# A change to a kernel

A Trainium2 kernel in Tile. Each change is traced through the code before it is run; then its result is given, and at the end why.

## The inputs

From the reference program:

~~~python
D_MODEL = 1024
BATCH = 1
SEQ = 1024
DEPTH = 1
PLE_DIM = 256
RMS_EPS = 1e-6
RWKV_HEADS = 8
RWKV_HEAD_DIM = 64
RWKV_WIDTH = RWKV_HEADS * RWKV_HEAD_DIM
DECAY_LORA = 64
AAA_LORA = 64
GATE_LORA = 128
GN_EPS = 64e-5
RWKV_COLS = 3 * RWKV_WIDTH + DECAY_LORA + AAA_LORA + GATE_LORA
DIFF_HEADS = 4
DIFF_HEAD_DIM = 64
DIFF_QK_WIDTH = DIFF_HEADS * 2 * DIFF_HEAD_DIM
DIFF_V_DIM = 2 * DIFF_HEAD_DIM
DIFF_V_WIDTH = DIFF_HEADS * DIFF_V_DIM
DIFF_COLS = 2 * DIFF_QK_WIDTH + DIFF_V_WIDTH
ROPE_THETA = 10000.0
Q_BLOCK = 128
GATE_COLS = 2 * D_MODEL
IN_COLS = RWKV_COLS + DIFF_COLS + GATE_COLS
N_GROUPS = 4
EXPERTS_PER_GROUP = 8
N_EXPERTS = N_GROUPS * EXPERTS_PER_GROUP
TOP_K = 2
EXPERT_FF = 512
ROW_BLOCK = 128
kernel_name = 'hybrid_rwkv7_diffattn_hmoe_block'
~~~

The reference program's inputs, by name, type and shape:

~~~text
x: float32 [1, 1024, 1024]
p: float32 [1, 1, 1024, 256]
norm_mix: float32 [1, 1024]
w_in: float32 [1, 1024, 5376]
rwkv_mu: float32 [1, 1792]
rwkv_w0: float32 [1, 512]
rwkv_w2: float32 [1, 64, 512]
rwkv_a0: float32 [1, 512]
rwkv_a2: float32 [1, 64, 512]
rwkv_g2: float32 [1, 128, 512]
rwkv_k_k: float32 [1, 512]
rwkv_k_a: float32 [1, 512]
rwkv_r_k: float32 [1, 8, 64]
rwkv_ln_w: float32 [1, 512]
rwkv_ln_b: float32 [1, 512]
q_norm: float32 [1, 64]
k_norm: float32 [1, 64]
lambda_q1: float32 [1, 64]
lambda_k1: float32 [1, 64]
lambda_q2: float32 [1, 64]
lambda_k2: float32 [1, 64]
subln_w: float32 [1, 128]
w_branch_rwkv: float32 [1, 512, 1024]
w_branch_diff: float32 [1, 512, 1024]
w_out: float32 [1, 1024, 1024]
norm_ffn: float32 [1, 1024]
w_group: float32 [1, 1024, 4]
b_group: float32 [1, 4]
w_expert_router: float32 [1, 1024, 32]
b_expert_router: float32 [1, 32]
w_gate: float32 [1, 32, 1024, 512]
w_up: float32 [1, 32, 1024, 512]
w_down: float32 [1, 32, 512, 1024]
norm_ple: float32 [1, 1024]
w_ple_gate: float32 [1, 1024, 1024]
w_ple_proj: float32 [1, 256, 1024]
~~~

## The kernel

This version passes the check below. Parts that the changes do not touch are left out, as marked.

~~~python
import math
from contextlib import ExitStack
from itertools import chain
import concourse.bass as bass
import concourse.tile as tile
from concourse import mybir
import concourse._compat as _compat
def _warn_once_fixed(msg, *args, **kwargs):
    pass
_compat.warn_once_per_call_stack = _warn_once_fixed
_compat.log.warn_once_per_call_stack = _warn_once_fixed
try:
    bass.log.warn_once_per_call_stack = _warn_once_fixed
except Exception:
    pass
F32 = mybir.dt.float32
F32R = mybir.dt.float32r
I32 = mybir.dt.int32
AF = mybir.ActivationFunctionType
OP = mybir.AluOpType
AX = mybir.AxisListType
PSUM = bass.MemoryType.PSUM
DRAM = bass.MemoryType.DRAM
S = 1024
D = 1024
NT = S // 128
KT = D // 128
W = 512
RC = 1792
DC = 1536
NH = 8
EPS = 1e-6
GN_EPS = 64e-5
NEG = -3.0e38
C0 = math.exp(-0.5)
LAM_INIT = 0.8 - 0.6
NE = 32
FF = 512
def bcast_rows(ap, n, parts=128, off=0):
    return bass.AP(tensor=ap.tensor, offset=ap.offset + off, ap=[[0, parts], [1, n]])
class Kern:
    def __init__(self, ctx, tc, A, out, dbg=None):
        self.ctx, self.tc, self.nc, self.A, self.out = ctx, tc, tc.nc, A, out
        self.dbg = dbg or {}
        self.ovat, self.npre = 17, 5
        self.flush = (self.ovat, NE - 1)
        self.pre, self.bigat = (0, 1, 1, 1, 1, 1, 2, 2), 1
        self.nearly, self.nhold = 0, 4
        self.w2seq = "sog sol sog l ogy l l l l"
        self.hv = 1
        self.atn, self.w1gap, self.w1n, self.fln = 2.6, 3, 1.5, 0.6
    def pool(self, name, bufs=1, space=None, ctx=None, side="left"):
        kw = {"reuse_waits": "tile", "side": side} if space is None else {"space": space}
        return (ctx or self.ctx).enter_context(self.tc.tile_pool(name=name, bufs=bufs, **kw))
    def mm3(self, ps, lh, ll, rh, rl, start, stop):
        mm = self.nc.tensor.matmul
        mm(ps, lh, rh, start=start, stop=False)
        mm(ps, lh, rl, start=False, stop=False)
        mm(ps, ll, rh, start=False, stop=stop)
    def split(self, hi, lo, src, scale=None, after=None):
        nc = self.nc
        if scale is None:
            a = nc.scalar.activation(hi, src, AF.Copy)
            b = nc.vector.tensor_tensor(lo, src, hi.bitcast(F32), op=OP.subtract)
            if after is not None:
                self.issue_after(a, after[0])
                self.issue_after(b, after[1])
        else:
            nc.scalar.activation(hi, src, AF.Copy, scale=scale)
            nc.vector.scalar_tensor_tensor(lo, src, scale, hi.bitcast(F32), op0=OP.mult, op1=OP.subtract)
    def rsqrt(self, pool, x, n, tag):
        nc = self.nc
        y = pool.tile([128, n], F32, name=tag + "y", tag=tag + "y")
        t = pool.tile([128, n], F32, name=tag + "t", tag=tag + "t")
        yi, xi = y.bitcast(I32), x.bitcast(I32)
        nc.vector.tensor_scalar(yi, xi, 1, None, op0=OP.arith_shift_right)
        nc.vector.tensor_scalar(yi, yi, -1.0, float(0x5F3759DF), op0=OP.mult, op1=OP.add)
        for _ in range(3):
            nc.vector.tensor_mul(t, y, y)
            nc.vector.scalar_tensor_tensor(t, t, -0.5, x, op0=OP.mult, op1=OP.mult)
            nc.vector.scalar_tensor_tensor(y, t, 1.5, y, op0=OP.add, op1=OP.mult)
        return y
    def consts(self):
        nc, A = self.nc, self.A
        cp = self.pool("consts")
        self.cp = cp
        jp = cp.tile([128, 128], F32, name="jp")
# ... lines 88 to 90 left out
        ident = cp.tile([128, 128], F32, name="ident")
        nc.vector.tensor_scalar(ident, jp, 0.0, None, op0=OP.is_equal)
        self.ident = ident
        self.mask = cp.tile([128, 512], F32, name="gmask")
        for b in range(4):
            nc.vector.tensor_scalar(self.mask[:, b * 128:(b + 1) * 128], jp, 0.0, None,
                                    op0=OP.is_ge if b % 2 else OP.is_gt)
    def wkv_consts(self, cp):
        nc, A = self.nc, self.A
        jp = self.jp
        pidx = cp.tile([128, 1], F32, name="pidx")
        nc.gpsimd.iota(pidx, pattern=[[0, 1]], base=0, channel_multiplier=1,
                       allow_small_or_imprecise_dtypes=True)
        self.ht = cp.tile([128, 2], F32, name="ht")
        nc.vector.tensor_scalar(self.ht[:, 0:1], pidx, 64.0, -C0, op0=OP.is_ge, op1=OP.mult)
        nc.vector.tensor_scalar(self.ht[:, 1:2], pidx, 64.0, -C0, op0=OP.is_lt, op1=OP.mult)
        self.tmat = cp.tile([128, 128], F32, name="tmat")
        nc.vector.tensor_scalar(self.tmat, self.mask[:, 128:256], -C0, None, op0=OP.mult)
        nc.vector.tensor_scalar(self.tmat, self.tmat, self.ht[:, 1:2], None, op0=OP.subtract)
        self.mu = cp.tile([128, RC], F32, name="mu")
        nc.sync.dma_start(self.mu, bcast_rows(A["rwkv_mu"], RC))
        self.wa0 = cp.tile([128, 2 * W], F32, name="wa0")
# ... lines 113 to 115 left out
        self.wa2 = cp.tile([128, W], F32, name="wa2")
        nc.sync.dma_start(self.wa2[:64], A["rwkv_w2"][0])
        nc.sync.dma_start(self.wa2[64:], A["rwkv_a2"][0])
        self.g2 = cp.tile([128, W], F32, name="g2")
        nc.sync.dma_start(self.g2, A["rwkv_g2"][0])
    def wkv_rows(self, cp, names):
        for nm in names:
            t = cp.tile([128, W], F32, name=nm)
            self.nc.sync.dma_start(t, bcast_rows(self.A["rwkv_" + nm], W))
            setattr(self, nm, t)
    def stage_a(self, q, mid):
        nc, A = self.nc, self.A
        nm = q.tile([128, D], F32, name="nmix")
        xs = []
        ss = q.tile([128, NT], F32, name="xss")
        sq = q.tile([128, D], F32, name="xsq")
        for t in range(NT):
            x = q.tile([128, D], F32, name=f"xt{t}")
# ... lines 134 to 148 left out
    def transpose_split(self, src, hi, lo, n, off):
        nc = self.nc
        for b in range(0, n, 4):
            ps = self.ps.tile([128, 4, 128], F32, name="tp", tag="sb"[b // 4], bufs=3)
            for i in range(4):
                nc.tensor.transpose(ps[:, i, :], src[:, (b + i) * 128:(b + i + 1) * 128], self.ident)
            self.split(hi[:, b:b + 4, off:off + 128], lo[:, b:b + 4, off:off + 128], ps)
    def load_w(self, src, c0, n):
        nc = self.nc
        hi = self.wp.tile([128, KT, 256], F32R, name="whi", bufs=2)
        lo = self.wp.tile([128, KT, 256], F32R, name="wlo", bufs=2)
        for b in range(2):
            raw = self.wp.tile([128, KT // 2, 256], F32, name="wraw", bufs=1)
            ks = slice(4 * b, 4 * b + 4)
            nc.sync.dma_start(raw, src[b * 512:(b + 1) * 512, c0:c0 + n].rearrange("(k p) n -> p k n", p=128))
            self.split(hi[:, ks], lo[:, ks], raw)
        return hi, lo
    def inproj_tok(self, w, dst, row0, dcol):
        nc = self.nc
        hi, lo = w
        for t2 in range(NT // 2):
            ps = self.ps.tile([128, 2, 256], F32, name="pj", tag="a", bufs=2)
# ... lines 171 to 177 left out
            ev = self.wp.tile([128, 2, 256], F32, name="pjev", bufs=2)
# ... lines 179 to 182 left out
    def rwkv_setup(self):
        nc = self.nc
        q = self.wk
        self.ln_w = q.tile([128, W], F32, name="ln_w")
        nc.sync.dma_start(self.ln_w, bcast_rows(self.A["rwkv_ln_w"], W))
        self.Sb = []
        for i in range(2):
            s = q.tile([128, 4, 128], F32, name=f"S{i}", tag=f"S{i}", bufs=1)
# ... lines 191 to 193 left out
        for i in range(2):
            if i == 0:
                a = q.tile([128, NH, 128], F32, name=f"Xd{i}", tag=f"Xd{i}", bufs=1)
                nc.gpsimd.memset(a, 0.0)
                self.Xd.append(a)
            b = q.tile([128, NH, 128], F32, name=f"XT{i}", tag=f"XT{i}", bufs=1)
            nc.gpsimd.memset(b, 0.0)
            self.XdT.append(b)
    def rwkv_prep(self, c):
        nc, q = self.nc, self.wq
        T = lambda n, shape, bufs=1: q.tile(shape, F32, name=n, tag=n, bufs=bufs)
        R = lambda n: q.tile([128, W], F32, name=n, tag="row", bufs=self.rowb)
        P = T(f"P{c % 2}", [128, RC], 1)
        nc.sync.dma_start(P, self.prd[c * 128 + 1:c * 128 + 129, :])
        Q = T("Q", [128, RC], 1)
# ... lines 209 to 219 left out
        pl = self.ps.tile([128, 512], F32, name="pl", tag="b", bufs=3)
# ... lines 221 to 226 left out
        for i in range(2):
            pu = self.ps.tile([128, W], F32, name="pu", tag="s", bufs=3)
# ... lines 229 to 231 left out
        nc.scalar.activation(ua, ua, AF.Tanh, scale=0.5)
        nc.vector.tensor_scalar(ua, ua, 0.5, 0.5, op0=OP.mult, op1=OP.add)
        sg, a = ua[:, 0, :], ua[:, 1, :]
        pg = self.ps.tile([128, W], F32, name="pg", tag="s", bufs=3)
# ... lines 236 to 239 left out
        pc = self.ps.tile([128, W], F32, name="pc", tag="s", bufs=3)
# ... lines 241 to 245 left out
        nc.scalar.activation(iv, pc, AF.Exp, scale=-1.0)
        nc.vector.scalar_tensor_tensor(ee, sg, C0, pc, op0=OP.mult, op1=OP.add)
        nc.scalar.activation(ee, ee, AF.Exp)
        pt = self.ps.tile([128, 4, 2], F32, name="pt", tag="s", bufs=3)
# ... lines 250 to 267 left out
        be = R("be")
        ka = R("ka")
        nc.gpsimd.tensor_tensor(be, kk, a, op=OP.mult)
# ... lines 271 to 285 left out
        AR = T("AR", [128, 4, 2, 128])
        BK = T("BK", [128, 4, 2, 128])
        n = 0
        for dst, srcs in ((AR, (al, rh)), (BK, (be, ka))):
            for half in range(2):
                ps = self.ps.tile([128, 2, 2, 128], F32, name="ptr", tag="b", bufs=3)
# ... lines 292 to 301 left out
        LT = T("LT", [128, NH, 128])
        for hb in range(2):
            ps = self.ps.tile([128, 4, 128], F32, name="pLT", tag="b", bufs=3)
# ... lines 305 to 317 left out
    def rwkv_gram(self, c, R):
        nc, q = self.nc, self.wk
        T = lambda n, shape, bufs=1: q.tile(shape, F32, name=n, tag=n, bufs=bufs)
        AR = T("AR", [128, 4, 2, 128], 2)
        BK = T("BK", [128, 4, 2, 128], 1)
# ... lines 323 to 328 left out
        XT = T("LT", [128, NH, 128], 1)
        nc.sync.dma_start(XT, self.sp["LT"][c])
        G = T("G", [128, NH, 3, 128], self.gb)
# ... lines 332 to 334 left out
        for h in range(NH):
# ... lines 336 to 338 left out
            ps = self.ps.tile([128, 3, 128], F32, name="pG", tag="s", bufs=3)
# ... lines 340 to 344 left out
    def rwkv_inv(self, c4, q, tag, bufs):
        nc = self.nc
        T = lambda n, shape, bufs=1: q.tile(shape, F32, name=n, tag=n, bufs=bufs)
        cs = slice(4 * c4, 4 * c4 + 4)
        big = lambda: T(tag, [128, 2, W], bufs).rearrange("p a n -> p (a n)").rearrange("p (i j) -> p i j", i=32)
        L = big()
        nc.sync.dma_start(L, self.ld[cs].rearrange("c h b s t -> (c h b) s t"))
        X = big()
# ... lines 353 to 366 left out
    def rwkv_levels(self, c, R):
        nc, q = self.nc, self.wk
        T = lambda n, shape, bufs=1: q.tile(shape, F32, name=n, tag=n, bufs=bufs)
        LT = R["LT"]
# ... lines 371 to 376 left out
        mm = nc.tensor.matmul
        Q = T("Q32", [128, NH, 32])
        ps = self.ps.tile([128, NH, 32], F32, name="pQ", tag="s", bufs=3)
# ... lines 380 to 386 left out
        ps = self.ps.tile([128, 2, NH, 32], F32, name="pQ2", tag="s", bufs=3)
# ... lines 388 to 397 left out
        Q = T("Q64", [128, NH, 64])
        ps = self.ps.tile([128, NH, 64], F32, name="pQ3", tag="s", bufs=3)
# ... lines 400 to 404 left out
        ps = self.ps.tile([128, NH, 64], F32, name="pQ4", tag="s", bufs=3)
# ... lines 406 to 410 left out
    def rwkv_step(self, c, R):
        nc, q = self.nc, self.wk
        T = lambda n, shape, bufs=1: q.tile(shape, F32, name=n, tag=n, bufs=bufs)
        G, AR, v, be, ka = R["G"], R["AR"], R["v"], R["be"], R["ka"]
        XT = self.XdT[c % 2]
        So, Sn = self.Sb[c % 2], self.Sb[(c + 1) % 2]
        mm = nc.tensor.matmul
# ... lines 418 to 420 left out
        ps = self.ps.tile([128, W], F32, name="pR", tag="b", bufs=3)
# ... lines 422 to 431 left out
        ps = self.ps.tile([128, W], F32, name="pS", tag="b", bufs=3)
# ... lines 433 to 439 left out
        if c < NT - 1:
# ... lines 441 to 443 left out
            ps = self.ps.tile([128, 4, 128], F32, name="pD", tag="b", bufs=3)
# ... lines 445 to 457 left out
    def rwkv_out(self, c, R):
        nc, q = self.nc, self.wk
        T = lambda n, shape, bufs=1: q.tile(shape, F32, name=n, tag=n, bufs=bufs)
        G, AR, v, sa = R["G"], R["AR"], R["v"], R["sa"]
        So = self.Sb[c % 2]
        mm = nc.tensor.matmul
        py = self.ps.tile([128, W], F32, name="pY", tag="b", bufs=3)
# ... lines 465 to 474 left out
        nc.vector.tensor_reduce(mn, h3(py), axis=AX.X, op=OP.add)
# ... lines 476 to 491 left out
        ps = self.ps.tile([128, 4, 128], F32, name="tpo", tag="b", bufs=3)
# ... lines 493 to 499 left out
    def attn_consts(self, cp):
        nc, A = self.nc, self.A
        self.cneg = cp.tile([128, 512], F32, name="cneg")
        nc.gpsimd.memset(self.cneg, 0.0)
        nc.vector.tensor_scalar(self.cneg[:, 384:512], self.jp, 0.0, NEG, op0=OP.is_gt, op1=OP.mult)
        cs = cp.tile([128, NT, 128], F32, name="cs", tag="at1", bufs=1)
        nc.sync.dma_start(cs, A["rope"].rearrange("(t p) n -> p t n", p=128))
        gq = cp.tile([128, 2, 64], F32, name="gq")
# ... lines 508 to 510 left out
        self.cg = cp.tile([128, NT, 2, 64], F32, name="cg")
        self.sgn = cp.tile([128, NT, 2, 64], F32, name="sgn")
# ... lines 513 to 519 left out
        lv = cp.tile([128, 4, 64], F32, name="lv")
        for i, nm in enumerate(("lambda_q1", "lambda_k1", "lambda_q2", "lambda_k2")):
            nc.sync.dma_start(lv[:, i], bcast_rows(A[nm], 64))
        lp = cp.tile([128, 2, 64], F32, name="lp")
        nc.vector.tensor_mul(lp[:, 0], lv[:, 0], lv[:, 1])
        nc.vector.tensor_mul(lp[:, 1], lv[:, 2], lv[:, 3])
        le = cp.tile([128, 2], F32, name="le")
        nc.vector.tensor_reduce(le, lp, axis=AX.X, op=OP.add)
        nc.scalar.activation(le, le, AF.Exp)
        self.nlam = cp.tile([128, 1], F32, name="nlam")
        nc.vector.tensor_sub(self.nlam, le[:, 1:2], le[:, 0:1])
        nc.vector.tensor_scalar(self.nlam, self.nlam, -LAM_INIT, None, op0=OP.add)
        self.sub = cp.tile([128, 128], F32, name="subw")
        nc.sync.dma_start(self.sub, bcast_rows(A["subln_w"], 128))
        nc.vector.tensor_scalar(self.sub, self.sub, 1.0 - LAM_INIT, None, op0=OP.mult)
    def attn_pre(self, h, b, qk):
        nc, q = self.nc, self.at
        T = lambda n, shape, bufs=1: q.tile(shape, F32, name=n, tag=n, bufs=bufs)
# ... lines 538 to 565 left out
    def attn_stack(self, qk, st):
        nc, q = self.nc, self.at
        T = lambda n, shape, bufs=1, dt=F32: q.tile(shape, dt, name=n, tag=n, bufs=bufs)
        Q = [T(f"Qs{c}", [128, S], 1, F32R) for c in range(2)]
        KH = [T(f"Kh{c}", [128, S], 1, F32R) for c in range(2)]
        KL = [T(f"Kl{c}", [128, S], 1, F32R) for c in range(2)]
        st.update(Q=Q, KH=KH, KL=KL)
        for b in range(2):
            bs = slice(b * 512, (b + 1) * 512)
            for c in range(2):
                for i in range(2):
                    ps = self.ps.tile([128, 4, 128], F32, name="tpa", tag="b", bufs=3)
# ... lines 578 to 590 left out
    def attention(self):
        nc, q = self.nc, self.at
        T = lambda n, shape, bufs=1, dt=F32: q.tile(shape, dt, name=n, tag=n, bufs=bufs)
        def load(h):
            qk = T("qk", [128, NT, 2, 128])
            return qk, chain(self.attn_pre(h, 0, qk), self.attn_pre(h, 1, qk))
        qk, pre = load(0)
# ... lines 598 to 629 left out
    def attn_scores(self, t, Q, KH, KL):
        nc, q = self.nc, self.at
        T = lambda n, shape, bufs=1: q.tile(shape, F32, name=n, tag=n, bufs=bufs)
# ... lines 633 to 635 left out
        for c in range(2):
            pss = []
            mx = T("mx", [128, 4], 6)
            for b in range(nb):
                w = min(512, n - b * 512)
                ps = self.ps.tile([128, 512], F32, name="sc", tag="s", bufs=3)
                qs, ks = slice(t * 128, (t + 1) * 128), slice(b * 512, b * 512 + w)
                nc.tensor.matmul(ps[:, :w], Q[c][:, qs], KH[c][:, ks], start=True, stop=False)
                nc.tensor.matmul(ps[:, :w], Q[c][:, qs], KL[c][:, ks], start=False, stop=True)
                if b < nb - 1:
                    nc.vector.tensor_reduce(mx[:, 0:1], ps[:, :w], axis=AX.X, op=OP.max)
                else:
                    nc.vector.tensor_tensor_reduce(ps[:, :w], ps[:, :w], self.cneg[:, 512 - w:], 1.0,
                                                   mx[:, 0:1] if b else NEG, OP.add, OP.max, mx[:, 1:2])
                pss.append((ps, w))
            nc.vector.tensor_scalar(mx[:, 1:2], mx[:, 1:2], -1.0, None, op0=OP.mult)
# ... lines 652 to 666 left out
    def attn_values(self, t, late, v, oh, os):
        nc, q = self.nc, self.at
        T = lambda n, shape, bufs=1: q.tile(shape, F32, name=n, tag=n, bufs=bufs)
# ... lines 670 to 672 left out
        for b in range(nb):
            m = min(4, t + 1 - 4 * b)
            ps = self.ps.tile([128, 4, 128], F32, name="tpb", tag="b", bufs=3)
# ... lines 676 to 679 left out
        po = self.ps.tile([128, 128], F32, name="po", tag="b", bufs=3)
        for kt in range(t + 1):
            nc.tensor.matmul(po, aT[:, kt, :], v[:, kt, :], start=(kt == 0), stop=(kt == t))
        nc.scalar.activation(oh[:, t, :], po, AF.Copy, scale=rc[:, 0:1])
        sq = T("osq", [128, 128], 2)
        nc.scalar.activation(sq, oh[:, t, :], AF.Square, accum_out=os[:, t:t + 1])
    def gates(self, w, b):
        nc = self.nc
        hi, lo = w
        for j in range(2):
            for half in range(2):
                ps = self.ps.tile([128, 512], F32, name="pg8", tag="a", bufs=2)
# ... lines 692 to 695 left out
                ev = self.wp.tile([128, 512], F32, name="pjev", bufs=2)
                nc.scalar.activation(ev, ps, AF.Tanh, scale=0.5)
                r = b * 256 + j * 128
                nc.scalar.dma_start(self.gd[r:r + 128, half * 512:half * 512 + 512], ev)
                yield
    def branch(self, i, half, oT, md):
        nc, q = self.nc, self.bp
        T = lambda n, shape, bufs=1, dt=F32: q.tile(shape, dt, name=n, tag=n, bufs=bufs)
        w = self.A[("w_branch_rwkv", "w_branch_diff")[i]]
        for j in range(KT):
            raw = T("braw", [128, 4, 128], 2)
            nc.sync.dma_start(raw, w[0, :, j * 128:(j + 1) * 128].rearrange("(k p) n -> p k n", p=128))
            wh = T("bwh", [128, 4, 128], 2, F32R)
            wl = T("bwl", [128, 4, 128], 2, F32R)
            self.split(wh, wl, raw)
            gt = T("bgt", [128, 512], 2)
            r = i * D + j * 128
            nc.sync.dma_start(gt, self.gd[r:r + 128, half * 512:half * 512 + 512])
            ps = self.ps.tile([128, 512], F32, name="pbr", tag="a", bufs=2)
            for k in range(4):
                self.mm3(ps, wh[:, k, :], wl[:, k, :], oT[0][:, k, :], oT[1][:, k, :], start=(k == 0), stop=(k == 3))
            if i:
                nc.vector.scalar_tensor_tensor(md[j // 4][:, j % 4, :], gt, 1.0, ps, op0=OP.add, op1=OP.mult)
            else:
                m = T("btm", [128, 512], 2)
                nc.vector.scalar_tensor_tensor(m, gt, 1.0, ps, op0=OP.add, op1=OP.mult)
# ... lines 722 to 724 left out
    def branch_diff(self, half, pool, md):
        nc = self.nc
        oT = [pool.tile([128, 4, 512], F32R, name=f"od{z}", tag=f"od{z}", bufs=1) for z in "hl"]
        for t in range(4):
            o = self.bp.tile([128, W], F32, name="orow", tag="orow", bufs=2)
            nc.sync.dma_start(o, self.od[half * 512 + t * 128:half * 512 + (t + 1) * 128, :])
            ps = self.ps.tile([128, 4, 128], F32, name="tpd", tag="a", bufs=2)
# ... lines 732 to 736 left out
        yield from self.branch(1, half, oT, md)
    def load_big(self, src, hi, lo):
        for k in range(0, KT, 2):
            raw = self.wdma(src, k, 2, D).rearrange("p (k n) -> p k n", k=2)
            for i in range(2):
                self.split(hi[:, k + i, :], lo[:, k + i, :], raw[:, i, :])
            yield
    def moe_consts(self, cp):
        nc, A = self.nc, self.A
        self.nffn = cp.tile([128, D], F32, name="nffn")
        nc.sync.dma_start(self.nffn, bcast_rows(A["norm_ffn"], D))
        self.wr = cp.tile([128, KT, 36], F32, name="wr")
        nc.sync.dma_start(self.wr[:, :, 0:4], A["w_group"][0].rearrange("(k p) n -> p k n", p=128))
        nc.sync.dma_start(self.wr[:, :, 4:36], A["w_expert_router"][0].rearrange("(k p) n -> p k n", p=128))
        nfc = cp.tile([128, KT], F32, name="nfc")
        nc.sync.dma_start(nfc, A["norm_ffn"][0].rearrange("(k p) -> p k", p=128))
        nc.vector.tensor_tensor(self.wr, self.wr, nfc[:, :, None].to_broadcast([128, KT, 36]), op=OP.mult)
        self.br = cp.tile([128, 36], F32, name="br")
        nc.sync.dma_start(self.br[:, 0:4], bcast_rows(A["b_group"], 4))
        nc.sync.dma_start(self.br[:, 4:36], bcast_rows(A["b_expert_router"], 32))
        self.desc4 = cp.tile([128, 4], F32, name="desc4")
        nc.vector.tensor_scalar(self.desc4, self.io128[:, :4], -1.0, 4.0, op0=OP.mult, op1=OP.add)
        self.desc8 = cp.tile([128, 8], F32, name="desc8")
        nc.vector.tensor_scalar(self.desc8, self.io128[:, :8], -1.0, 8.0, op0=OP.mult, op1=OP.add)
        self.ustr = cp.tile([128, 128], F32, name="ustr")
        nc.vector.tensor_scalar(self.ustr, self.jp, 0.0, None, op0=OP.is_gt)
    def out_proj(self, t, md, mm, w_hi, w_lo):
        nc, q = self.nc, self.rp
        T = lambda n, shape, bufs=1, dt=F32: q.tile(shape, dt, name=n, tag=n, bufs=bufs)
        rows = slice(t * 128, (t + 1) * 128)
        x = T("x2", [128, D], 3)
        nc.sync.dma_start(x, self.A["x"][0, rows, :])
        m_hi = mm.tile([128, KT, 128], F32R, name="mhi", tag="mhi", bufs=2)
        m_lo = mm.tile([128, KT, 128], F32R, name="mlo", tag="mlo", bufs=2)
        o = (t % 4) * 128
        for i in range(2):
            self.split(m_hi[:, 4 * i:4 * i + 4, :], m_lo[:, 4 * i:4 * i + 4, :], md[i][:, :, o:o + 128], scale=0.5)
        o = 0
        for b in range(2):
            ps = self.ps.tile([128, 512], F32, name="pox", tag="a", bufs=2)
# ... lines 777 to 781 left out
        self.x2st = nc.sync.dma_start(self.x2d[rows, :], x)
        if "x2" in self.dbg:
            nc.sync.dma_start(self.dbg["x2"][rows, :], x)
        h2 = mm.tile([128, D], F32, name="h2", tag="h2", bufs=2)
        ss = T("rss", [128, 1], 2)
        nc.scalar.activation(h2, x, AF.Square, accum_out=ss)
        nc.vector.tensor_scalar(ss, ss, 1.0 / D, EPS, op0=OP.mult, op1=OP.add)
        r = self.rsqrt(q, ss, 1, "rr")
        nc.vector.scalar_tensor_tensor(h2, x, r, self.nffn, op0=OP.mult, op1=OP.mult)
        self.h2st = nc.sync.dma_start(self.h2d[rows, :], h2)
        hT = mm.tile([128, KT, 128], F32, name="h2T", tag="h2T", bufs=2)
        for b in range(2):
            ps = self.ps.tile([128, 4, 128], F32, name="tpr", tag="b", bufs=3)
            for i in range(4):
                k = 4 * b + i
                nc.tensor.transpose(ps[:, i, :], x[:, k * 128:(k + 1) * 128], self.ident)
            nc.scalar.activation(hT[:, 4 * b:4 * b + 4, :], ps, AF.Copy)
        pl = self.ps.tile([128, 36], F32, name="plg", tag="b", bufs=3)
        for k in range(KT):
            nc.tensor.matmul(pl, hT[:, k, :], self.wr[:, k, :], start=(k == 0), stop=(k == KT - 1))
        lg = T("lg", [128, 36], 2)
        nc.vector.scalar_tensor_tensor(lg, pl, r, self.br, op0=OP.mult, op1=OP.add)
        yield
        m = T("gm", [128, 8], 2)
        V = nc.vector
# ... lines 807 to 823 left out
        for i in range(2):
            src = es[:, 2 * i]
            V.tensor_reduce(m[:, 6 + i:7 + i], src, axis=AX.X, op=OP.max)
            V.scalar_tensor_tensor(es[:, 4], src, m[:, 6 + i:7 + i], self.desc8, op0=OP.is_equal, op1=OP.mult)
            V.tensor_reduce(m[:, 0:1], es[:, 4], axis=AX.X, op=OP.max)
            V.tensor_scalar(es[:, 5], es[:, 4], m[:, 0:1], None, op0=OP.is_equal)
# ... lines 830 to 842 left out
        pp = self.ps.tile([128, 32], F32, name="ppos", tag="b", bufs=3)
        nc.tensor.matmul(pp, self.ustr, ms, start=True, stop=(t == 0))
        if t:
            nc.tensor.matmul(pp, self.ones, self.mrun, start=False, stop=True)
        tmp = T("ptmp", [128, 2, 32], 2)
        V.tensor_tensor(tmp, oh[:, t], pp[:, None, :].to_broadcast([128, 2, 32]), op=OP.mult)
        V.tensor_reduce(self.pos[:, t], tmp, axis=AX.X, op=OP.add)
        for i in range(2):
            rid = T("rid", [128, 1], 2)
            V.tensor_scalar(rid, self.tokid, 2.0, float(t * 256 + i + 1), op0=OP.mult, op1=OP.add)
            P = T("ponehot", [128, 128], 2)
            R = T("rtab", [128, 32], 2)
# ... lines 855 to 857 left out
        if t == 0:
            V.tensor_copy(self.mrun, ms)
        else:
            V.tensor_add(self.mrun, self.mrun, ms)
    def ids_of(self, ps, ids, nb):
        V = self.nc.vector
        f = self.rt.tile([128, 32], F32, name="tabf", tag="tabf", bufs=2)[:, :nb]
        V.tensor_scalar(f, ps, 0.5, 8192.0, op0=OP.is_le, op1=OP.mult)
        V.scalar_tensor_tensor(f, ps, -1.0, f, op0=OP.add, op1=OP.add)
        V.tensor_copy(ids[:, 0], f)
        return V.tensor_scalar(ids[:, 1], ids[:, 0], 1, None, op0=OP.arith_shift_right)
    def overflow(self, q):
        nc, V = self.nc, self.nc.vector
        T = lambda n, shape, bufs=1, dt=F32: q.tile(shape, dt, name=n, tag=n, bufs=bufs)
# ... lines 872 to 920 left out
        for g in range(2):
            P = T("owr", [128, 8, 128])
            R = T("rtab", [128, 8, 16])
# ... lines 924 to 935 left out
            if g == 0:
                V.tensor_copy(acc, ps)
            else:
                V.tensor_add(acc, acc, ps)
        self.ids_of(acc, self.ido, 16)
    def weights(self, e):
        return [self.A[n][0, e] for n in ("w_gate", "w_up", "w_down")]
    def raw(self, dt=F32):
        n = self.nraw % (self.prb + 4)
        self.nraw += 1
        if n >= self.prb:
            return self.mdtile((n - self.prb) // 2, dt)
        return self.ep.tile([128, 2 * D], dt, name="ewp", tag="ewp", bufs=self.prb)
    def mdtile(self, i, dt=F32):
        return self.mdp.tile([128, 2 * D], dt, name=f"md{i}", tag=f"md{i}", bufs=2)
    def wdma(self, src, k, kn, cn, raw=None, after=None, sync=False):
        if raw is None:
            raw = self.raw()
        ld = self.nc.sync.dma_start(raw.rearrange("p (k n) -> p k n", n=cn), src[k * 128:(k + kn) * 128, :]
                                    .rearrange("(k p) n -> p k n", p=128))
        if after is not None:
            self.issue_after(ld, after, sync)
        return raw
    def issue_after(self, a, b, sync=False):
        C = mybir.DependencyClass
        self.tc.add_manual_dep(a.ins, b.ins.name, mybir.DependencyInfo(C.Sync if sync else C.NoSync,
                                                                      mybir.DependencyReason.DATA), reason="order")
    def wload(self, src, k, kn, cn, raw=None, pre="e", scale=None, pool=False):
        if raw is None:
            own = None if pre == "e" else self.xp.tile([128, kn * cn], F32, name="owr", tag="owr", bufs=1)
            raw = self.wdma(src, k, kn, cn, own)
        q, n = (self.wsp, self.hib) if pre == "e" else (self.xp, 1)
        w = [q.tile([128, kn * cn], F32R, name=pre + "w" + z, tag=pre + "w" + z, bufs=n) for z in "hl"]
        if scale is None:
            if pool:
                self.nc.gpsimd.tensor_copy(w[0], raw)
                self.nc.gpsimd.tensor_tensor(w[1], raw, w[0].bitcast(F32), op=OP.subtract)
            else:
                self.split(*w, raw, after=(self.lastexp, self.lastid) if pre == "e" else None)
        else:
            for i in range(kn):
                cs = slice(i * cn, (i + 1) * cn)
                self.split(w[0][:, cs], w[1][:, cs], raw[:, cs], scale=scale[:, i:i + 1])
        return [a.rearrange("p (k n) -> p k n", n=cn) for a in w]
    def moe_psum(self):
        t = lambda n, tag, b: self.ps.tile([128, 512], F32, name=n, tag=tag, bufs=b)
        self.pgu = [[t("pg0", "a", 2), t("pu0", "a", 2)], [t("pg1", "s", 3), t("pu1", "s", 3)]]
        self.pey = [t("pey0", "b", 3), t("pey1", "b", 3)]
        self.ptp = [t("ptp0", "s", 3), t("ptp1", "b", 3)]
        self.ntp = 0
    def tp4(self, src, b, n=4):
        ps = self.ptp[self.ntp % 2].rearrange("p (a n) -> p a n", a=4)[:, :n, :]
        self.ntp += 1
        for i in range(n):
            k = n * b + i
            self.nc.tensor.transpose(ps[:, i, :], src[:, k * 128:(k + 1) * 128], self.ident)
        return ps
    def et(self, n, shape, dt=F32):
        return self.xp.tile(shape, dt, name="e" + n, tag="e" + n, bufs=2)
    def expert_x(self, tid):
        xg = self.xg[self.nblk % 2]
        self.nblk += 1
        self.lastx = self.nc.gpsimd.indirect_dma_start(out=xg, out_offset=None, in_=self.h2d,
                                          in_offset=bass.IndirectOffsetOnAxis(ap=tid, axis=0),
                                          bounds_check=S - 1, oob_is_err=False)
        xh = self.et("xh", [128, KT, 128], F32R)
        xl = self.et("xl", [128, KT, 128], F32R)
        for b in range(2):
            self.split(xh[:, 4 * b:4 * b + 4, :], xl[:, 4 * b:4 * b + 4, :], self.tp4(xg, b))
        return xh, xl
    def expert_up(self, x, P, ws, k0):
        for w, ps in zip(ws, P):
            hi, lo = w
            for i in range(hi.shape[1]):
                k = k0 + i
                self.mm3(ps, x[0][:, k, :], x[1][:, k, :], hi[:, i, :], lo[:, i, :],
                         start=(k == 0), stop=(k == KT - 1))
    def expert_act(self, P):
        ac = self.et("ac", [128, FF])
        self.nc.scalar.activation(ac, P[0], AF.Silu)
        self.nc.vector.tensor_mul(ac, ac, P[1])
        return ac
    def expert_down(self, ac, rid, ws):
# ... lines 1019 to 1023 left out
        for hi, lo in ws:
            kn = hi.shape[1]
            for b in range(2):
                cs = slice(b * 512, (b + 1) * 512)
                for i in range(kn):
                    self.mm3(self.pey[b], ah[:, k + i, :], al[:, k + i, :], hi[:, i, cs], lo[:, i, cs],
                             start=(k + i == 0), stop=(k + i == 3))
            k += kn
        for b in range(2):
            self.nc.scalar.activation(y[:, b * 512:(b + 1) * 512], self.pey[b], AF.Copy)
        return self.nc.gpsimd.indirect_dma_start(out=self.yd, out_offset=bass.IndirectOffsetOnAxis(ap=rid, axis=0),
                                                 in_=y, in_offset=None, bounds_check=2 * S - 1, oob_is_err=False)
    def weight_order(self):
        up, down, order = [], [], []
        for e in range(NE):
            wg, wu, wd = self.weights(e)
            up.append([(w, k, 4, FF) for k in (0, 4) for w in (wg, wu)])
            down.append([(wd, k, 2, D) for k in (0, 2)])
        for e in range(NE):
            order += up[e][:2]
            if e and e - 1 not in self.flush:
                order += down[e - 1]
            order += up[e][2:]
            if e in self.flush:
                order += down[e]
        return order
    def experts(self, raws, early, between):
        order = self.weight_order()
        hold = {}
        load = lambda n: self.wdma(*order[n], after=hold.get(n), sync=True)
        raws = list(raws)
        done = 0
        def weight():
            nonlocal done
            if not raws:
                raws.append(load(done))
            done += 1
            raw = raws.pop(0)
            return early.pop(0) if early else self.wload(*order[done - 1], raw)
        sent, prev = [], None
        def down():
            e, ac = prev
            st = self.expert_down(ac, self.ids[:, 0, e:e + 1], (weight() for _ in range(2)))
            for s in sent:
                self.tc.declare_no_dep(st.ins, s.ins, reason="rows of other assignments")
            sent.append(st)
            self.lasty = st
        for e in range(NE):
            x = self.expert_x(self.ids[:, 1, e:e + 1])
            P = self.pgu[e % 2]
            if not e:
                hold.update({n: self.lastx for n in range(len(raws), len(raws) + self.nhold)})
            self.expert_up(x, P, (weight() for _ in range(2)), 0)
            if prev is not None:
                down()
            self.expert_up(x, P, (weight() for _ in range(2)), 4)
            prev = e, self.expert_act(P)
            if e in self.flush:
                down()
                prev = None
                if e < NE - 1:
                    hold.update({n: sent[-1] for n in range(done + self.npre, done + 9)})
                    raws += [load(n) for n in range(done, done + 9)]
            between(e)
    def overflow_loop(self):
        nc, tc, A = self.nc, self.tc, self.A
        n = nc.values_load(self.ebi[0:1, 16:17], min_val=0, max_val=15)
        with tc.For_i(0, n, 1) as i:
            e = nc.values_load(self.ebi[0:1, bass.ds(i, 1)], engines=[mybir.EngineType.SP],
                               min_val=0, max_val=NE - 1)
            nc.vector.tensor_copy(self.idc, self.ido[:, :, bass.ds(i, 1)].rearrange("p a b -> p (a b)"))
            wg, wu, wd = [A[nm][0, bass.ds(e, 1)].rearrange("o k n -> (o k) n") for nm in ("w_gate", "w_up", "w_down")]
            x = self.expert_x(self.idc[:, 1:2])
            for k in range(0, KT, 2):
                self.expert_up(x, self.pgu[0], (self.wload(w, k, 2, FF, pre="o") for w in (wg, wu)), k)
            self.expert_down(self.expert_act(self.pgu[0]), self.idc[:, 0:1],
                             (self.wload(wd, k, 1, D, pre="o") for k in range(4)))
    def ple_proj(self):
        nc, A = self.nc, self.A
        rows = lambda t: t.rearrange("p (k n) -> p k n", k=2)
        raw = rows(self.wdma(A["w_ple_proj"][0], 0, 2, D))
        for i in range(2):
            self.wdma(A["p"][0, 0], 4 * i, 4, 256, self.xg[i])
        wh, wl = [rows(self.raw(F32R)) for _ in range(2)]
        for k in range(2):
            self.split(wh[:, k, :], wl[:, k, :], raw[:, k, :])
        self.wpg = [self.wdma(A["w_ple_gate"][0], 2 * i, 2, D) for i in range(4)]
        out = []
        for t in range(NT):
            ps = self.tp4(self.xg[t // 4], t % 4, 2)
            ph = self.et("ah", [128, 4, 128], F32R)[:, 0:2, :]
            pl = self.et("al", [128, 4, 128], F32R)[:, 0:2, :]
            self.split(ph, pl, ps)
            if t < 6 and t % 2 == 0:
                o = rows(self.raw())
            elif t >= 6:
                o = self.ow("hl"[t - 6]).rearrange("p (k n) -> p k n", k=1)
            for b in range(2):
                cs = slice(b * 512, (b + 1) * 512)
                ps = self.ps.tile([128, 512], F32, name="ppp", tag="a", bufs=2)
                for k in range(2):
                    self.mm3(ps, ph[:, k, :], pl[:, k, :], wh[:, k, cs], wl[:, k, cs], start=(k == 0), stop=(k == 1))
                nc.scalar.activation(o[:, t % 2 if t < 6 else 0, cs], ps, AF.Copy)
            out.append(o[:, t % 2 if t < 6 else 0])
        return out
    def ow(self, z):
        return self.xp.tile([128, D], F32, name="ow" + z, tag="ow" + z, bufs=1)
    def final_load(self, t):
        x = self.et("ye", [128, D]) if t % 3 else self.ow("r")
        y = self.raw().rearrange("p (k n) -> p k n", k=2)
        ld = self.nc.sync.dma_start(x, self.x2d[t * 128:(t + 1) * 128, :])
        self.nc.sync.dma_start(y, self.yd[t * 256:(t + 1) * 256, :].rearrange("(p k) n -> p k n", k=2))
        if t:
            self.issue_after(ld, self.lasty, sync=True)
        return x, y
    def final(self, t, w, pp, x, y):
        nc, pool = self.nc, self.xp
        T = lambda n, shape, bufs=1, dt=F32: pool.tile(shape, dt, name=n, tag=n, bufs=bufs)
# ... lines 1142 to 1153 left out
        hl = self.et("xl", [128, KT, 128], F32R)
        for b in range(2):
            ps = self.ps.tile([128, 4, 128], F32, name="tpf", tag="b", bufs=3)
# ... lines 1157 to 1160 left out
        for b in range(2):
            cs = slice(b * 512, (b + 1) * 512)
            ps = self.ps.tile([128, 512], F32, name="pfg", tag="a", bufs=2)
# ... lines 1164 to 1172 left out
def advance(g):
    return next(g, StopIteration) is not StopIteration
def rope_const():
    import numpy as np
    inv = (np.float32(10000.0) ** (-np.arange(0, 64, 2, dtype=np.float32) / np.float32(64))).astype(np.float32)
    ang = np.arange(S, dtype=np.float32)[:, None] * inv[None, :]
    c, s = np.cos(ang), np.sin(ang)
    return np.ascontiguousarray(np.concatenate([c, c, -s, s], axis=1).astype(np.float32))
def CONSTS():
    return {"rope": rope_const()}
def build(tc, A, out, dbg=None):
    with ExitStack() as ctx:
        K = Kern(ctx, tc, A, out, dbg)
        nc = tc.nc
        K.ps = K.pool("psum", 1, PSUM)
        dr = K.pool("dram", 1, DRAM)
        dt = lambda n, shape, d=F32: dr.tile(shape, d, name=n)
        K.prd = dt("prd", [S + 1, RC])
        K.pdd = dt("pdd", [S, DC])
        K.ld = dt("ld", [NT, NH, 4, 32, 32])
        K.xd = dt("xd", [NT, NH, 4, 32, 32])
        K.sp = {"LT": dt("spLT", [NT, 128, NH, 128]), "AR": dt("spAR", [NT, 128, 4, 2, 128]), "BK": dt("spBK", [NT, 128, 4, 2, 128]),
                "rows": dt("sprows", [NT, 128, 5, W])}
        K.spi = {"v": 0, "be": 1, "ka": 2, "vb": 3, "g": 4}
        K.gd = dt("gd", [2 * D, S])
        K.od = dt("od", [S, W])
        K.x2d = dt("x2d", [S, D])
        K.h2d = dt("h2d", [S, D])
        K.yd = dt("yd", [2 * S, D])
        K.consts()
        rt = K.pool("rt")
        K.rt = rt
        K.oh = rt.tile([128, NT, 2, NE], F32, name="oh_all")
        K.wt = rt.tile([128, NT, 2], F32, name="wt")
        K.pos = rt.tile([128, NT, 2], F32, name="pos")
        K.mrun = rt.tile([128, NE], F32, name="mrun")
        K.ids = rt.tile([128, 2, 32], I32, name="ids")
        K.ido = rt.tile([128, 2, 16], I32, name="ido")
        K.idc = rt.tile([128, 2], I32, name="idc")
        K.ebi = rt.tile([128, 17], I32, name="ebi")
        K.hd = rt.tile([128, NT, 4, 2], F32, name="hd")
        K.io128 = rt.tile([128, 128], F32, name="io128")
        nc.gpsimd.iota(K.io128, pattern=[[1, 128]], base=0, channel_multiplier=0,
                       allow_small_or_imprecise_dtypes=True)
        K.ones = rt.tile([128, 128], F32, name="ones")
        nc.vector.memset(K.ones, 1.0)
        K.tokid = rt.tile([128, 1], F32, name="tokid")
        nc.gpsimd.iota(K.tokid, pattern=[[0, 1]], base=0, channel_multiplier=1,
                       allow_small_or_imprecise_dtypes=True)
        win = A["w_in"][0]
        L, R = ExitStack(), ExitStack()
        LP = ExitStack()
        hp = K.pool("hT", ctx=LP)
        K.hT_hi = [hp.tile([128, KT, 512], F32R, name=f"hh{i}") for i in range(2)]
        K.hT_lo = [hp.tile([128, KT, 512], F32R, name=f"hl{i}") for i in range(2)]
        K.wp = K.pool("wp", ctx=LP)
# ... lines 1229 to 1236 left out
        K.at = K.pool("at", ctx=R, side="right")
        K.attn_consts(K.at)
        def dense():
            for n, (kind, b) in enumerate(order):
# ... lines 1241 to 1245 left out
                elif kind == "d":
                    g = K.inproj_tok(ws[n], K.pdd, 0, b * 256)
                else:
                    g = K.gates(ws[n], b)
                for _ in g:
                    yield
        def w1():
# ... lines 1253 to 1255 left out
            zt = K.wq.tile([128, RC], F32, name="Q", tag="Q", bufs=1)
# ... lines 1257 to 1270 left out
        def w2():
# ... lines 1272 to 1274 left out
            for c in range(-1, NT + 1):
                gen["o"] = gen.get("y", iter(()))
                gen["s"] = K.rwkv_step(c, Rs[c]) if 0 <= c < NT else iter(())
                gen["y"] = K.rwkv_out(c, Rs[c]) if 0 <= c < NT else iter(())
                gen["g"] = K.rwkv_gram(c + 1, Rs[c + 1]) if c + 1 < NT else iter(())
                gen["l"] = K.rwkv_levels(c + 1, Rs[c + 1]) if c + 1 < NT else iter(())
                for grp in K.w2seq.split():
                    for z in grp:
# ... lines 1283 to 1291 left out
        def pump(g, n):
            K.credit += n
            while K.credit >= 1:
                K.credit -= 1
                if not advance(g):
                    return False
            return True
        gen, n, K.credit = K.attention(), 0, 0
        for _ in dense():
# ... lines 1301 to 1311 left out
        for _ in gen:
# ... lines 1313 to 1316 left out
        K.mdp = K.pool("md", side="right")
        md = [[K.mdtile(i).rearrange("p (k n) -> p k n", k=4) for _ in range(2)] for i in range(2)]
        ob = [K.pool("ob1", ctx=B1, side="right")]
        K.bp = K.pool("bp", ctx=B1, side="right")
        ob.insert(0, K.pool("ob0", ctx=B2, side="right"))
        K.orT = [[ob[i].tile([128, 4, 512], F32R, name=f"or{i}{z}") for z in "hl"] for i in range(2)]
        K.gb = 2
        K.wk = K.pool("wk", ctx=LP)
# ... lines 1325 to 1327 left out
        K.credit = 0
# ... lines 1329 to 1331 left out
        for _ in chain(fill, late):
# ... lines 1333 to 1335 left out
        K.ep = K.pool("ep")
        wop = K.pool("wop", ctx=L)
        w_hi = wop.tile([128, KT, D], F32R, name="woh")
        w_lo = wop.tile([128, KT, D], F32R, name="wol")
        K.prb, K.nraw = 5, 0
        order = K.weight_order()
        raws = []
        big = K.load_big(A["w_out"][0], w_hi, w_lo)
        for i, _ in enumerate(K.branch(0, 1, K.orT[1], md[1])):
            if i >= K.bigat:
                advance(big)
        for _ in big:
            pass
        K.nraw = 0
        B1.close()
        K.rp = K.pool("rp", ctx=R, side="right")
        K.moe_consts(K.rp)
        K.ptab = K.ps.tile([128, NE], F32, name="ptab", tag="s", bufs=3)
        prev = iter(())
        for t in range(NT):
# ... lines 1356 to 1358 left out
            prev = g
            for _ in range(K.pre[t]):
                raws.append(K.wdma(*order[len(raws)], after=K.x2st if t < NT - 1 else K.h2st))
        L.close()
        K.wsp = K.pool("wsp", ctx=L)
        K.hib = 4
        early = [K.wload(*order[i], raws[i], pool=True) for i in range(K.nearly)]
        advance(prev)
        K.lastid = K.ids_of(K.ptab, K.ids, 32)
        R.close()
        K.xp = K.pool("xp", ctx=L)
        K.xg = [K.xp.tile([128, D], F32, name=f"xg{i}") for i in range(2)]
        K.nblk = 0
        K.nple = K.xp.tile([128, KT], F32, name="nple")
        nc.sync.dma_start(K.nple, A["norm_ple"][0].rearrange("(k p) -> p k", p=128))
        for t in K.xg:
            nc.gpsimd.memset(t, 0.0)
        K.moe_psum()
        ovf = K.overflow(K.xp)
        def between(e):
            if e >= 2:
                advance(ovf)
            if e == K.ovat:
                K.overflow_loop()
        K.experts(raws, early, between)
        pp = K.ple_proj()
        w = [K.wload(A["w_ple_gate"][0], 2 * i, 2, D, K.wpg[i], scale=K.nple[:, 2 * i:2 * i + 2]) for i in range(4)]
        pre = [K.final_load(0), K.final_load(1)]
        for t in range(NT):
            if t + 2 < NT:
                pre.append(K.final_load(t + 2))
            K.final(t, w, pp[t], *pre[t])
        L.close()
_INS = ["x", "p", "norm_mix", "w_in", "rwkv_mu", "rwkv_w0", "rwkv_w2", "rwkv_a0", "rwkv_a2", "rwkv_g2",
        "rwkv_k_k", "rwkv_k_a", "rwkv_r_k", "rwkv_ln_w", "rwkv_ln_b", "q_norm", "k_norm",
        "lambda_q1", "lambda_k1", "lambda_q2", "lambda_k2", "subln_w", "w_branch_rwkv",
        "w_branch_diff", "w_out", "norm_ffn", "w_group", "b_group", "w_expert_router",
        "b_expert_router", "w_gate", "w_up", "w_down", "norm_ple", "w_ple_gate", "w_ple_proj"]
def kernel(**inputs):
    import numpy as np
    import concourse.bacc as bacc
    from concourse.bass_utils import run_bass_kernel_spmd
    nc = bacc.Bacc("TRN2", target_bir_lowering=False, num_devices=1)
    arrays, args = {}, {}
    for name in _INS:
        arrays[name] = np.ascontiguousarray(inputs[name])
    arrays.update(CONSTS())
    for name, a in arrays.items():
        args[name] = nc.dram_tensor(f"in_{name}_dram", a.shape, mybir.dt.from_np(a.dtype), kind="ExternalInput").ap()
    out = nc.dram_tensor("out_0_dram", (S, D), F32, kind="ExternalOutput").ap()
# ... lines 1409 to 1413 left out
~~~

## The check

Each version is built for the chip and then run in the instruction-level simulator with its race detector on. The run must end, and the outputs must be finite and agree with the reference within bounds. A version can fail by a data race, a semaphore race, a deadlock, NaN or inf, wrong values, a read of memory that it has not written, or a refusal by the build. The simulator fills memory that was never written with NaN and refuses most reads of bytes that still belong to an earlier tile. Tile gives a tile its slot at its first write; tiles of one tag take their slots in the order in which the code first writes them, while other ready work may be reordered; a deadlock over slots is found when the kernel is built. The race detector takes semaphore waits and drains, with what follows from them, as order. Queue order serves between TensorE's matmuls and transposes, except in the row-tile case below; on another engine it does not order a compute instruction's write after an earlier compute instruction's read, whatever the distance. It also counts as data races, when nothing orders them, two engines on one PSUM bank and 32-partition quadrant, reads included; two matmuls from different row tiles of one tiling mode into one bank and quadrant; and two Pool instructions in which different Q7 cores both read or both write the same 16 partitions, the cores being counted from each operand's start partition. A wait on an engine's compute instruction covers its earlier compute instructions. Most reads of SBUF or PSUM bytes last written under another tensor's name are refused, padding included.

## Change 1, to the kernel above

~~~diff
--- before.py
+++ after.py
@@ -44,7 +44,7 @@
         self.dbg = dbg or {}
         self.ovat, self.npre = 17, 5
         self.flush = (self.ovat, NE - 1)
-        self.pre, self.bigat = (0, 1, 1, 1, 1, 1, 2, 2), 1
+        self.pre, self.bigat = (0, 1, 2, 2, 1, 1, 2, 2), 1
         self.nearly, self.nhold = 0, 4
         self.w2seq = "sog sol sog l ogy l l l l"
         self.hv = 1
@@ -764,7 +764,7 @@
         nc, q = self.nc, self.rp
         T = lambda n, shape, bufs=1, dt=F32: q.tile(shape, dt, name=n, tag=n, bufs=bufs)
         rows = slice(t * 128, (t + 1) * 128)
-        x = T("x2", [128, D], 3)
+        x = T("x2", [128, D], 2)
         nc.sync.dma_start(x, self.A["x"][0, rows, :])
         m_hi = mm.tile([128, KT, 128], F32R, name="mhi", tag="mhi", bufs=2)
         m_lo = mm.tile([128, KT, 128], F32R, name="mlo", tag="mlo", bufs=2)
@@ -789,7 +789,7 @@
         r = self.rsqrt(q, ss, 1, "rr")
         nc.vector.scalar_tensor_tensor(h2, x, r, self.nffn, op0=OP.mult, op1=OP.mult)
         self.h2st = nc.sync.dma_start(self.h2d[rows, :], h2)
-        hT = mm.tile([128, KT, 128], F32, name="h2T", tag="h2T", bufs=2)
+        hT = mm.tile([128, KT, 128], F32, name="h2T", tag="h2T", bufs=1)
         for b in range(2):
             ps = self.ps.tile([128, 4, 128], F32, name="tpr", tag="b", bufs=3)
             for i in range(4):
@@ -960,12 +960,15 @@
         C = mybir.DependencyClass
         self.tc.add_manual_dep(a.ins, b.ins.name, mybir.DependencyInfo(C.Sync if sync else C.NoSync,
                                                                       mybir.DependencyReason.DATA), reason="order")
-    def wload(self, src, k, kn, cn, raw=None, pre="e", scale=None, pool=False):
+    def wload(self, src, k, kn, cn, raw=None, pre="e", scale=None, pool=False, ring=False):
         if raw is None:
             own = None if pre == "e" else self.xp.tile([128, kn * cn], F32, name="owr", tag="owr", bufs=1)
             raw = self.wdma(src, k, kn, cn, own)
         q, n = (self.wsp, self.hib) if pre == "e" else (self.xp, 1)
-        w = [q.tile([128, kn * cn], F32R, name=pre + "w" + z, tag=pre + "w" + z, bufs=n) for z in "hl"]
+        if ring:
+            w = [self.raw(F32R) for _ in range(2)]
+        else:
+            w = [q.tile([128, kn * cn], F32R, name=pre + "w" + z, tag=pre + "w" + z, bufs=n) for z in "hl"]
         if scale is None:
             if pool:
                 self.nc.gpsimd.tensor_copy(w[0], raw)
@@ -1337,7 +1340,7 @@
         wop = K.pool("wop", ctx=L)
         w_hi = wop.tile([128, KT, D], F32R, name="woh")
         w_lo = wop.tile([128, KT, D], F32R, name="wol")
-        K.prb, K.nraw = 5, 0
+        K.prb, K.nraw = 7, 0
         order = K.weight_order()
         raws = []
         big = K.load_big(A["w_out"][0], w_hi, w_lo)
@@ -1361,7 +1364,7 @@
                 raws.append(K.wdma(*order[len(raws)], after=K.x2st if t < NT - 1 else K.h2st))
         L.close()
         K.wsp = K.pool("wsp", ctx=L)
-        K.hib = 4
+        K.hib = 3
         early = [K.wload(*order[i], raws[i], pool=True) for i in range(K.nearly)]
         advance(prev)
         K.lastid = K.ids_of(K.ptab, K.ids, 32)
@@ -1382,7 +1385,7 @@
                 K.overflow_loop()
         K.experts(raws, early, between)
         pp = K.ple_proj()
-        w = [K.wload(A["w_ple_gate"][0], 2 * i, 2, D, K.wpg[i], scale=K.nple[:, 2 * i:2 * i + 2]) for i in range(4)]
+        w = [K.wload(A["w_ple_gate"][0], 2 * i, 2, D, K.wpg[i], scale=K.nple[:, 2 * i:2 * i + 2], ring=i == 3) for i in range(4)]
         pre = [K.final_load(0), K.final_load(1)]
         for t in range(NT):
             if t + 2 < NT:
~~~

### Trace

1. The diff, hunk by hunk.
 - `self.pre` becomes (0,1,2,2,1,1,2,2): the sum goes from 9 to 11 weight loads issued during `out_proj`.
 - Tag `x2` goes from 3 to 2 bufs (4 KiB each).
 - Tag `h2T` goes from 2 to 1 buf (4 KiB).
 - `wload` gains `ring`: the pair comes from `self.raw(F32R)` twice instead of tags `ewh`/`ewl`.
 - `K.prb` goes from 5 to 7: `ewp` has 7 slots of 8 KiB, and the ring modulus goes from 9 to 11.
 - `K.hib` goes from 4 to 3: one fewer `ewh`/`ewl` pair (16 KiB).
 - The PLE gate load uses `ring=i == 3`.

2. Ring indices at the start. `n = self.nraw % (self.prb + 4)`: 0..6 are `ewp`, 7 and 8 `md0`, 9 and 10 `md1`. `load_big` runs k=0,2,4,6, so it takes n=0..3, all `ewp`, while md holds the branch sums. Then `K.nraw = 0`. No md slot is touched early.

3. The 11 loads in `out_proj`. Cumulative counts after t=0..7 are 0,1,3,5,6,7,9,11. Raws 0..6 are out by t=5, all `ewp`. The tag has 7 slots, 4 of which `load_big` used; those are freed by its splits, which `out_proj` itself needs. Raws 7,8 (t=6) take `md0`, and raws 9,10 (t=7) take `md1`.
 Could `md0` still be wanted? `md = [[K.mdtile(i)...` makes `md[0]` two `md0` tiles and `md[1]` two `md1` tiles. The column offset `o = (t % 4) * 128` means one half serves four t, so `md0` is last read at t=3 and `md1` at t=7. The driving lines 1356-1358 are left out, but the md reads stand ahead of `h2st` inside `out_proj`, and the t=7 loads are ordered after that store. The old schedule also gave `md0` at t=6 and `md1` at t=7. A load into md waits for the release by those splits, so no cycle forms.

4. `x2` at 2 bufs. `x` is loaded, updated, stored to `x2d`, squared, used for `h2` and transposed, all before the first `yield`. The printed code after the yield works on `es`, `m`, `pp`; lines 807-823 are left out. Does x(t+2) wait on something behind it? It waits on the last uses of x of t (the store, the square, `h2` and the transposes), which stand earlier in the code. Tile adds the wait.

5. `h2T` at 1 buf. The ACT copy into hT of t+1 must wait for the `plg` matmuls of t. Could the t+1 transposes get ahead and hold all PSUM slots? `tpr` and `plg` share tag "b" with 3 slots, and tiles of one tag are first written in code order, so `plg` of t gets its slot before `tpr` of t+1. The wait points backwards only; the cost is overlap.

6. Experts. `hold` now covers loads 11..14 (`len(raws)` = 11), waiting on `lastx`, the gather of expert 0. That gather depends on `ids` and `h2d`, not on these loads. Later `weight()` loads one at a time when `raws` is empty. `ewh`/`ewl` with 3 slots: `zip(ws, P)` consumes one pair, runs its matmuls and pulls the next, so three pairs never need to coexist here.

7. The flush at e=17. `done` = 18*6 = 108. Nine loads 108..116 follow; 108 % 11 = 9, so they take `md1`, `md1`, then `ewp` seven times. Formerly 108 % 9 = 0 put five `ewp` first, matching `npre` = 5. Is that match needed? The hold only delays 113..116 until the last scatter, `sent[-1]`. The scatter needs its own down weights, already loaded, so no load waits on itself. Nine fit in 11 slots, 2 in `md1` and 7 in `ewp`. The overflow loop uses `owr` and tags `owh`/`owl`, not the ring.

8. The tail. `nraw` = 192, and 192 % 11 = 5. `ple_proj` takes: raw 5; wh 6; wl 7 (`md0`); `wpg` 8 (`md0`), 9 and 10 (`md1`), 0 (`ewp`); o at t=0,2,4: 1,2,3. Then `w` for i=0..2 uses the three `ew` pairs exactly, which all stay live through `final`. For i=3 the pair is n=4,5, both `ewp`.
 `ewp` allocations from raw on: raw, wh, wpg3, o0, o2, o4, w3h, w3l. That is eight in seven slots; w3l needs the slot of raw, whose last readers are the splits at the top of `ple_proj`. It is free.

9. `final_load` y: n=6,7,8,9,10,0,1,2. y0 (`ewp`) follows wh, last read by the `ppp` matmuls. y1 and y2 (`md0`) follow wl and `wpg[0]`; y3 and y4 (`md1`) follow `wpg[1]`, `wpg[2]`, whose splits come earlier. y5 (`ewp`) follows wpg3, released by the i=3 splits. y6 is asked for at t=4, after `final(0)` and `final(1)` consumed o0; y7 at t=5, after o2 was consumed by t=3. The w3 pair at n=4,5 is never asked back, since the last index is 2. Had the ring been shorter, w3 and y could have locked; here every wait points to earlier code.

10. Legality of the ring pair. `raw(F32R)` is [128, 2048]; `kn * cn` = 2*1024 = 2048. The scaled split writes both `cs` slices of hi and lo through ACT and VectorE before `final` reads them. `wh`, `wl` already had F32R in this ring, so the matmul operands have the same form.

11. Space in the routing phase, bytes per partition. Consts 3072, rt 4128, ep 7*8192 = 57344, wop 65536, md 32768: 162848. rp constants (nffn 4096, wr 1152, ustr 512, rest 256): 6016, giving 168864. x2 8192; mhi, mlo, h2 8192 each; h2T 4096: 205728. Small printed tags (ponehot 1024, rtab 256, ptmp 512, lg 320, others about 256): about 208096. The Trainium skill gives about 208 KiB usable, 212992 bytes. About 4.8 KiB remain for the unseen `es`, `ms` and similar, each a few hundred bytes: it fits.

12. Space while `branch(0, 1, ...)` runs beside ep and wop: 162848 + ob1 16384 + bp (braw, bwh, bwl, bgt, btm, orow at 4096 each = 24576) = 203808, under the limit by about 9 KiB. This presumes that ob0 and the LP pools are closed in the unseen lines 1333-1335; the separate `B2` stack suits that, but it is not shown. In the expert phase ep +16 KiB and wsp −16 KiB cancel.

13. Weighing. No race or wait cycle came out: each shortened tag waits on earlier code. The riskiest new access is the i=3 pair in the ring, closed by the index walk in steps 8 and 9. The remaining doubt is space in steps 11 and 12, where some tiles are not printed. The forecast is a pass, with a build refusal for space as the alternative.

Verdict before the run: it passes the check (chance of passing: 78 in 100).

### Result

The version passed the check.

## Why change 1 passed

A near version deadlocked:

~~~text
DeadlockException: Deadlock detected!
Tile ewh_16608 (needed by I-16610, InstActivation from kernel.py::69) is waiting for a slot of tag 'ewh' (without tag= or offset=, a tile's tag is its name) of pool 'wsp' (bufs=3); all of that tag's slots are held by ewh_16590, ewh_16596, ewh_16602.
Tile ewp_16914 (needed by I-16916, InstDMACopy from kernel.py::1135) is waiting for a slot of tag 'ewp' (without tag= or offset=, a tile's tag is its name) of pool 'ep' (bufs=5); all of that tag's slots are held by ewp_16407, ewp_16415, ewp_16460, ewp_16505, ewp_16615.
[cut]
~~~

From that version to this one (the hunks that bear on the fault; 3 others are left out):

~~~diff
--- before.py
+++ after.py
@@ -961,10 +961,13 @@
         self.tc.add_manual_dep(a.ins, b.ins.name, mybir.DependencyInfo(C.Sync if sync else C.NoSync,
                                                                       mybir.DependencyReason.DATA), reason="order")
-    def wload(self, src, k, kn, cn, raw=None, pre="e", scale=None, pool=False):
+    def wload(self, src, k, kn, cn, raw=None, pre="e", scale=None, pool=False, ring=False):
         if raw is None:
             own = None if pre == "e" else self.xp.tile([128, kn * cn], F32, name="owr", tag="owr", bufs=1)
             raw = self.wdma(src, k, kn, cn, own)
         q, n = (self.wsp, self.hib) if pre == "e" else (self.xp, 1)
-        w = [q.tile([128, kn * cn], F32R, name=pre + "w" + z, tag=pre + "w" + z, bufs=n) for z in "hl"]
+        if ring:
+            w = [self.raw(F32R) for _ in range(2)]
+        else:
+            w = [q.tile([128, kn * cn], F32R, name=pre + "w" + z, tag=pre + "w" + z, bufs=n) for z in "hl"]
         if scale is None:
             if pool:
@@ -1338,5 +1341,5 @@
         w_hi = wop.tile([128, KT, D], F32R, name="woh")
         w_lo = wop.tile([128, KT, D], F32R, name="wol")
-        K.prb, K.nraw = 5, 0
+        K.prb, K.nraw = 7, 0
         order = K.weight_order()
         raws = []
@@ -1383,5 +1386,5 @@
         K.experts(raws, early, between)
         pp = K.ple_proj()
-        w = [K.wload(A["w_ple_gate"][0], 2 * i, 2, D, K.wpg[i], scale=K.nple[:, 2 * i:2 * i + 2]) for i in range(4)]
+        w = [K.wload(A["w_ple_gate"][0], 2 * i, 2, D, K.wpg[i], scale=K.nple[:, 2 * i:2 * i + 2], ring=i == 3) for i in range(4)]
         pre = [K.final_load(0), K.final_load(1)]
         for t in range(NT):
~~~

The change could most easily have broken at the four `w_ple_gate` pairs. All four go to every `K.final` call, so none can be released before the tail, while `K.hib = 3` gives `ewh` and `ewl` three slots each. What keeps it right is `ring=i == 3`: the fourth pair comes from `self.raw(F32R)`.

The rule is in the message: a tile waits while all slots of its tag are held. In the near version, the fourth gate tile `ewh_16608` waits on `ewh_16590`, `ewh_16596` and `ewh_16602`, the first three gate pairs. Their readers stand in `final`, further on. The `ewp_16914` wait follows: by index with `prb` 5 it is likely y of t=5, and the holders are likely `wpg[3]`, three `o` tiles and y of t=0. `wpg[3]` cannot be freed until the blocked split runs.

In the passing version `192 % 11` is 5, so the ring pair takes n=4 and n=5, both `ewp`. Eight `ewp` tiles meet seven slots, and the eighth takes that of `raw`, last read by the splits at the top of `ple_proj`. Whether the ring pair would also fit with `prb` 5 is not run.

On a chip. No chip run of this version is shown, and a pass in the simulator leaves that open.

The trace in hindsight. No step that the verdict rests on proves false here; one count in step 11 is short. Step 8 decided it: it counts three `ew` pairs live through `final` and places the fourth in the ring. Step 9 then shows that no y tile waits on a tile freed later in the code. The recounts hold for 11 early loads, `done` 108 and `nraw` 192. Step 11's `rt 4128` leaves out the two `tabf` slots that `ids_of` takes from the same pool, 256 bytes, so its sum is about 208352 against about 208 KiB (about 212,800 bytes), and step 12's sum rises by the same 256; both still fit. Steps 3, 11 and 12 rested partly on left-out lines (the `out_proj` calls, `es` and `ms`, the closing of `ob0` and `LP`), and step 8 on the unprinted use of `w` in `final`, which the near run's held slots support. The pass settles the space doubt of steps 11 and 12 for the build.

To carry over. When a change lowers the slots of a tag, count the tiles of that tag that must be live together at every use, the tail included. If one is moved to a shared ring, walk the ring's index and each tag's slots through to the last allocation.
